# A change to a kernel

A Trainium2 kernel in raw Bass. Each change is traced through the code before it is run; then its result is given, and at the end why.

## The inputs

From the reference program:

~~~python
D_MODEL = 1024
BATCH = 1
SEQ = 256
DEPTH = 2
GRID_W = 64
CTX_LEN = 256
BLOCK = 128
EPS = 1e-6
ROPE_THETA = 10000.0
A_HEADS = 8
A_KV_HEADS = 2
A_HEAD_DIM = 128
A_Q = A_HEADS * A_HEAD_DIM
A_KV = A_KV_HEADS * A_HEAD_DIM
B_WIDTH = 512
B_CONV = 31
EVEN_IN = A_Q + 2 * A_KV + 2 * B_WIDTH
EVEN_OUT = A_Q + B_WIDTH
C_HEADS = 16
C_KV_HEADS = 2
C_HEAD_DIM = 64
C_WINDOW = 128
C_Q = C_HEADS * C_HEAD_DIM
C_KV = C_KV_HEADS * C_HEAD_DIM
D_INNER = 1024
D_HEAD_DIM = 64
D_HEADS = D_INNER // D_HEAD_DIM
D_STATE = 128
D_GROUPS = 2
D_CONV = 5
D_CHUNK = 128
D_XBC = D_INNER + 2 * D_GROUPS * D_STATE
ODD_CTX_LO = C_Q
ODD_CTX_HI = C_Q + 2 * C_KV + D_XBC + 2 * D_HEADS
ODD_IN = ODD_CTX_HI + D_INNER
ODD_OUT = C_Q + D_INNER
FFN_HIDDEN = -(-8 * D_MODEL // (3 * 256)) * 256
kernel_name = 'hybrid_prefix_diffusion_trunk'
~~~

The reference program's inputs, by name, type and shape:

~~~text
x: float32 [1, 256, 1024]
c: float32 [1, 1024]
ctx: float32 [1, 256, 1024]
c_ctx: float32 [1024]
mod_w: float32 [2, 1024, 6144]
mod_b: float32 [2, 6144]
norm1_g: float32 [2, 1024]
norm2_g: float32 [2, 1024]
ffn_w_in: float32 [2, 1024, 5632]
ffn_w_out: float32 [2, 2816, 1024]
ev_w_in: float32 [1, 1024, 2560]
ev_w_out: float32 [1, 1536, 1024]
ev_q_g: float32 [1, 128]
ev_k_g: float32 [1, 128]
ev_dw_w: float32 [1, 31, 512]
ev_dw_b: float32 [1, 512]
ev_cn_g: float32 [1, 512]
ev_cn_b: float32 [1, 512]
od_w_in: float32 [1, 1024, 3872]
od_w_out: float32 [1, 2048, 1024]
od_q_g: float32 [1, 64]
od_k_g: float32 [1, 64]
od_sink: float32 [1, 16]
od_conv_w: float32 [1, 5, 1536]
od_conv_b: float32 [1, 1536]
od_dt_bias: float32 [1, 2, 16]
od_A_log: float32 [1, 2, 16]
od_D: float32 [1, 16]
od_gnorm_g: float32 [1, 1024]
~~~

## The kernel

This version passes the check below. Parts that the changes do not touch are left out, as marked.

~~~python
import math
from contextlib import ExitStack
import numpy as np
import concourse.bass as bass
from concourse import mybir
F32 = mybir.dt.float32
F32R = mybir.dt.float32r
BF16 = mybir.dt.bfloat16
ALU = mybir.AluOpType
ACT = mybir.ActivationFunctionType
AX = mybir.AxisListType
P = 128
D = 1024
KD = D // P
# ... lines 15 to 17 left out
TT = T // P
LT = LAT // P
# ... lines 20 to 26 left out
C_HEADS, C_HD, C_WINDOW = 16, 64, 128
S_HEADS, S_HD, S_STATE, S_GROUPS, S_CONV = 16, 64, 128, 2, 5
S_INNER = S_HEADS * S_HD
# ... lines 30 to 92 left out
DWB, CNG, CNB, CVB, GNG, CVEC, AQG, AKG, CQG, CKG, CVW = 128, 132, 136, 140, 152, 160, 176, 177, 178, 179, 180
# ... lines 94 to 109 left out
def build_trunk(nc, a, out):
    with ExitStack() as ctx:
# ... lines 112 to 124 left out
        def view(name, shape, offset, dtype=F32):
            return nc.alloc_sbuf_tensor_at(name, [P] + list(shape), dtype, offset=offset)
        r_x, r_h, r_big = region(KD * T * 4), region(2 * KD * T * 4), region(2 * 12 * T * 4)
# ... lines 128 to 132 left out
        hid_hi = view("hid_hi", [12, T], r_big, F32R)
        hid_lo = view("hid_lo", [12, T], r_big + 12 * T * 4, F32R)
        mixC_hi = view("mixC_hi", [16, LAT], r_big, F32R)
        mixC_lo = view("mixC_lo", [16, LAT], r_big + 16 * LAT * 4, F32R)
# ... lines 137 to 147 left out
        qsc = view("qsc", [TT, 16], region(256))
        r_sm = region(192)
        sm, smC = view("sm", [3, 8], r_sm), view("smC", [3, 8, 2], r_sm)
# ... lines 151 to 153 left out
        ysum, epsc = small[:, 0:4], small[:, 4:5]
        DTB, ALOG, DSK, SINK = rows[:, 0:32], rows[:, 32:64], rows[:, 64:80], rows[:, 80:96]
        assert VEC_N == DWW + B_CONV * BT
        xin = view("xin", [TT, D], r_h)
        vrow = view("vrow", [3, P], r_big)
# ... lines 159 to 169 left out
        sgate = view("sgate", [BT, T], r_big)
        sqA = view("sqA", [2, 2, T], r_big + 8192)
        ptap = view("ptap", [T], r_big + 20480)
        ropeT = view("ropeT", [2, LAT], r_big + 32768 - 2048)
        V = view("V", [TT, A_KV * A_HD], r_big + 8 * T * 4)
        Y = view("Y", [BT, T], r_big + 20 * T * 4)
# ... lines 176 to 182 left out
        qrow = view("qrow", [P], r_big)
        krt = view("krt", [2 * P], r_big + 24576)
# ... lines 185 to 187 left out
        Vc = view("Vc", [TT, 2 * C_HD], r_misc + 14336)
# ... lines 189 to 192 left out
        dts = view("dts", [8, TT * 32], r_misc + 24576)
        dt_, da = dts[:, 6, :], dts[:, 7, :]
        XB = view("XB", [XBC_T, 2, LAT + S_CONV - 1], r_big)
        r_xc = r_big + 24960
        XC = view("XC", [10, T], r_xc)
        Cc = view("Cc", [S_GROUPS, LAT], r_xc + 10 * T * 4)
# ... lines 199 to 205 stand in the diff
        yN = view("yN", [KD, LAT], r_h + 20480)
        yrs = view("yrs", [LAT], r_h + 28672)
        yroot = view("yroot", [2, P], r_h + 29696)
        EX = view("EX", [14, 16], r_xc + 22528)
# ... lines 210 to 224 left out
        otile = view("otile", [LT, D], r_h)
# ... lines 226 to 228 left out
        acc = psum("acc", [P, 4, 512])
# ... lines 230 to 236 left out
        def s(name):
            if name not in S:
                S[name] = sem(name)
            return S[name]
# ... lines 241 to 253 left out
        C_Q = C_HEADS * C_HD
        C_X = C_Q + 4 * C_HD
# ... lines 256 to 261 left out
        for n, (_, src, col) in enumerate(blocksA):
# ... lines 263 to 271 left out
        for k, item in enumerate(ev_out_blocks[3:]):
# ... lines 273 to 275 left out
        def add_ffn(l):
            FF.append((len(stream), NW()))
            for half, nt in enumerate(HALF):
# ... lines 279 to 293 left out
        for n, (kind, src, col) in enumerate(blocksC):
# ... lines 295 to 306 left out
        from_w = view("from_w", [2, S_INNER], r_split + idle)
        SCALED = {(0, 0): from_w[:, 0, :], (1, 0): from_w[:, 1, :], (1, 1): XW[:, 0, :], (0, 1): XW[:, 1, :]}
        seg = view("seg", [4, 512], r_split + 16384 + idle)
        w_raw = [r for r, i in enumerate(stream) if i[0] == "w"]
        m_raw = [r for r, i in enumerate(stream) if i[0] == "mod"]
        w_index = {r: n for n, r in enumerate(w_raw)}
        m_index = {r: n for n, r in enumerate(m_raw)}
# ... lines 314 to 336 left out
        def _(sp):
            for t in range(0, TT, LT):
                src = (a["x"] if t < LT else a["ctx"])[0]
                sp.dma_start(xin[:, t:t + LT, :], src.rearrange("(t p) d -> p t d", p=P)).then_inc(s("x_loaded"), 16)
# ... lines 341 to 430 left out
            sp.wait_ge(s("out_stored"), 16 * 2 * LT)
# ... lines 432 to 462 left out
        RB = lambda q: (p5[:, :], p6, p7, pmod[:, :])[q % 4]
# ... lines 464 to 517 left out
        def _(act):
# ... lines 519 to 532 left out
            for f in range(1, KD, 2):
                act.wait_ge(s("xT_done"), f + 1)
                A(X[:, f, :], acc[:, f % 4, :], ACT.Copy).then_inc(s("xT_act"), 1)
# ... lines 536 to 545 left out
            def root(n, t):
                act.wait_ge(s("ss_mm"), KD * (n + 1))
                used = 32 * (t // P)
# ... lines 549 to 562 left out
            for f in range(KD):
                act.wait_ge(s("h_ready"), f + 1)
                A(Hhi[:, f, :], n_h0[:, f, :], ACT.Copy).then_inc(s("h_hi"), 1)
# ... lines 566 to 578 left out
            for n, (kind, _, _) in enumerate(blocksA):
# ... lines 580 to 597 left out
                if kind in ("k", "q"):
# ... lines 599 to 604 left out
                    A(QK[:, 2 * nk:2 * nk + 2, :], acc[:, lo:lo + 2, :], ACT.Copy,
                      scale=vec[:, g0:g0 + 1]).then_inc(read_act, 1)
                    nk += 1
                if nk == 2 and kind == "q":
                    act.wait_ge(s("aux_done"), 1)
                    A(krt[:, :], p5[:, 0:2 * P], ACT.Sqrt, scale=1.0 / A_HD, bias=epsc[:, 0:1]).then_inc(s("krt_ready"), 1)
            act.wait_ge(s("qrow_T"), 1)
            A(qsc[:, :, :], p5[:, 0:P].rearrange("p (t h) -> p t h", t=TT)[:, :, 0:16], ACT.Sqrt, scale=1.0 / A_HD,
              bias=epsc[:, 0:1]).then_inc(s("qsc_root"), 1)
            def attention(layer, units, O_hi, tile_units, pr, prT, nk_of, qcol, at_end, sink=None, between=None):
                n0 = layer * 32
                def out_hi(tile):
                    act.wait_ge(s("pv_done"), n0 + tile_units * (tile + 1))
                    w = tile_units * P if layer == 0 else LAT
                    A(O_hi[:, tile, 0:w], po[tile % 2][:, 0:w], ACT.Copy).then_inc(s("o_hi"), 1)
                def exp(u):
# ... lines 621 to 625 left out
                    A(pr[:, u % 3, c0 * P:T], sbank[u % 3][:, c0 * P:T], ACT.Exp, scale=qcol(u),
                      bias=sm[:, u % 3, 1:2], accum_out=sm[:, u % 3, 2:3]).then_inc(s("exp_done"), 1)
                    if sink is not None:
                        A(sm[:, u % 3, 3:4], sink(u), ACT.Exp, bias=sm[:, u % 3, 1:2]).then_inc(s("sink_done"), 1)
# ... lines 630 to 640 left out
            def copy_T(u, n, nk_of, prT):
# ... lines 642 to 645 left out
                A(prT[:, u % 2, 0:w], acc[:, 2 + u % 2, 0:w], ACT.Copy).then_inc(s("pT_copied"), 1)
# ... lines 647 to 656 left out
            def conv_activation():
                split(A_OUT + 1)
                for n, i in enumerate(CONV_ORDER):
# ... lines 660 to 663 left out
                    step(A(yz[:, i % 2, :], yc[:, i, :], ACT.Silu, scale=vec[:, CNG + i:CNG + i + 1],
                           bias=vec[:, CNB + i:CNB + i + 1]))
                    A(hid_hi[:, 8 + i, :], yz[:, i % 2, :], ACT.Copy).then_inc(s("mixA_hi"), 1)
# ... lines 667 to 680 left out
            def ffn(l, t):
                w = FF[l][1]
                for half, nt in enumerate(HALF):
# ... lines 684 to 688 left out
                    def up(w, q, it, pair, per, hcol):
                        split(w + q + 2, it)
                        act.wait_ge(read_dve, at(FFN_READS[l][2 * half]["dve"] + pair + 1, it, per))
                        A(hcol, f_h[:, :, 0:t], ACT.Copy).then_inc(s("hid_hi_done"), 1)
# ... lines 693 to 722 left out
            def xs_copy(k):
                act.wait_ge(s("xsT_done"), k + 1)
                A(xs_half(k), XS_BANK[k][:, :].rearrange("p (b n) -> p b n", b=2), ACT.Copy).then_inc(s("xs_act"), 1)
            for n, (kind, _, _) in enumerate(blocksC):
# ... lines 727 to 729 left out
                if n == 5:
                    act.wait_ge(s("dt_ready"), 1)
                    step(A(dts[:, 1, :], dts[:, 0, :], ACT.Abs))
                    step(A(dts[:, 1, :], dts[:, 1, :], ACT.Exp, scale=-1.0))
                    act.wait_ge(s("rows_loaded"), 64)
                    A(dts[:, 2, 0:32], ALOG, ACT.Exp).then_inc(s("spexp_ready"), 1)
# ... lines 736 to 746 left out
                if kind == "x":
# ... lines 748 to 750 left out
                    if j < 5:
                        for i in range(2):
                            ins = A(XB[:, 2 * j + i, :, 2:2 + LAT], acc[:, lo + i, :].rearrange("p (s t) -> p s t", s=2),
                                    ACT.Copy)
# ... lines 755 to 758 left out
                    else:
                        A(XB[:, 10:12, 0, 2:2 + LAT], acc[:, lo:lo + 2, 0:LAT], ACT.Copy).then_inc(read_act, 1)
                elif kind == "dt":
                    A(dtT[:, :], acc[:, lo, :], ACT.Copy).then_inc(read_act, 1)
                elif kind == "kv":
                    step(A(sqK, acc[:, lo, :].rearrange("p (s t) -> p s t", s=2), ACT.Square))
                    step(A(Kc[:, :], acc[:, lo, :], ACT.Copy, scale=vec[:, CKG:CKG + 1]))
                    A(vT[:, :], acc[:, lo + 1, :], ACT.Copy).then_inc(read_act, 1)
                elif kind == "q":
# ... lines 768 to 770 left out
                    A(Q[:, 2 * nq:2 * nq + 2, :], acc[:, lo:lo + 2, 0:LAT], ACT.Copy, scale=vec[:, CQG:CQG + 1])\
                        .then_inc(read_act, 1)
                    if nq == 0:
                        act.wait_ge(s("aux_done"), 6)
                        A(kroot, p5[:, :].rearrange("p (s t) -> p s t", s=2), ACT.Sqrt, scale=1.0 / C_HD, bias=epsc[:, 0:1])\
                            .then_inc(s("krt_ready"), 1)
                        act.wait_ge(s("vT_done"), 1)
                        A(Vc[:, :, :], pmod[:, :].rearrange("p (t n) -> p t n", t=TT), ACT.Copy).then_inc(s("v_ready"), 1)
                        act.wait_ge(s("da_ready"), 1)
                        step(A(dts[:, 1, 0:64], dts[:, 1, 0:64], ACT.Ln))
                        A(dts[:, 1, 0:64], dts[:, 1, 0:64], ACT.Copy, scale=-1.0).then_inc(s("lnd_ready"), 1)
                    if nq == 2:
# ... lines 783 to 785 left out
                        A(rowF[0:16, :], p5[0:16, :], ACT.Copy).then_inc(s("part_ready"), 1)
                        A(rowG[32:48, :], p5[32:48, :], ACT.Copy).then_inc(s("part_ready"), 1)
                        A(EX[:, :, :], pmod[:, 0:224].rearrange("p (n h) -> p n h", n=14), ACT.Exp)\
                            .then_inc(s("ex_ready"), 1)
                    if nq == 3:
                        act.wait_ge(s("rest_ready"), 2)
                        A(two(rowF[32:48, :]), restF, ACT.Copy).then_inc(s("part_ready"), 1)
                        A(two(rowG[0:16, :]), restG, ACT.Copy).then_inc(s("part_ready"), 1)
                    nq += 1
# ... lines 795 to 822 stand in the diff
            def gated_hi(p):
                if p == 0:
                    act.wait_ge(s("yrs_spread"), 1)
                    A(yrs[:, :], p5[:, 0:LAT], ACT.Copy).then_inc(s("yrs_ready"), 1)
                if 2 <= p <= 5:
                    for f in (2 * p - 4, 2 * p - 3):
                        act.wait_ge(s("yn_C"), f + 1)
                        A(mixC_hi[:, 8 + f, :], yN[:, f, :], ACT.Copy).then_inc(s("mixC_hi_done"), 1)
            def exp_pair(p):
# ... lines 832 to 835 left out
                for e in range(2):
                    h = 2 * tile + e
                    A(probC[:, p % 3, e, :], acc[:, 2 * ((p + 1) % 2) + e, :], ACT.Exp, scale=qsc[:, t, h:h + 1],
                      bias=smC[:, p % 3, 1, e:e + 1], accum_out=smC[:, p % 3, 2, e:e + 1]).then_inc(s("expC_done"), 1)
                act.wait_ge(s("skC_ready"), p + 1)
                A(smC[:, p % 3, 3, :], smC[:, p % 3, 7, :], ACT.Exp).then_inc(s("sinkC_done"), 1)
            def out_hi_C(tile):
                act.wait_ge(s("pvC_done"), 2 * tile + 2)
                A(mixC_hi[:, tile, :], p5[:, 0:LAT], ACT.Copy).then_inc(s("o_hi"), 1)
            exp_pair(0)
            for p in range(PAIRS):
# ... lines 847 to 851 left out
                A(probTC[:, p % 2, :, :], p67[:, :, :], ACT.Copy).then_inc(s("pTC_copied"), 1)
# ... lines 853 to 860 left out
            act.wait_ge(s("oT_done1"), 4 * LT)
            A(otile[:, 1, 512:1024], OUT_BANK[1][1][:, :], ACT.Copy).then_inc(s("out_ready1"), 1)
        @block.vector
        def _(dve):
# ... lines 865 to 867 left out
            V_.memset(epsc[:, :], EPS).then_inc(s("cvec_zero"), 1)
            V_.memset(cvec[:, :, :], 0.0).then_inc(s("cvec_zero"), 1)
            for f in range(0, KD, 2):
                if f == 4:
                    dve.wait_ge(s("vec_T"), 1)
                    V_.tensor_copy(vec[:, :], p7[:, 0:VEC_N]).then_inc(s("vec_ready"), 1)
                    step(V_.tensor_tensor(both_parts[0:4, :], cst("ident", 0, 2, 0, 4), cst("ident", 2, 4, 0, 4), ALU.add))
# ... lines 875 to 877 left out
            def mod_first(f0):
                b0 = MODB + f0
                for v in range(2):
                    src = pmod[:, 0:256].rearrange("p (b g c) -> p g b c", b=2, g=4)[:, :, :, v]
                    step(V_.tensor_tensor(mod[:, 0, f0:f0 + KD, v].rearrange("p (g b) -> p g b", g=4), src,
                                          vec[:, b0:b0 + KD].rearrange("p (g b) -> p g b", g=4), ALU.add))
            def first_scale():
# ... lines 885 to 888 left out
                for v in range(2):
                    step(V_.scalar_tensor_tensor(out=gain[:, 0, :, v], in0=mod[:, 0, SC1:SC1 + KD, v], scalar=1.0,
                                                 in1=vec[:, N1G:N1G + KD], op0=ALU.add, op1=ALU.mult))
# ... lines 892 to 909 left out
            def shifted_low():
                for f in range(KD):
                    dve.wait_ge(s("h2_hi"), f + 1)
                    for v in range(2):
                        cols = slice(v * LAT, (v + 1) * LAT)
                        ins = V_.scalar_tensor_tensor(out=Hlo[:, f, cols], in0=n_h0[:, f, cols],
                                                      scalar=mod[:, 0, SH1 + f, v:v + 1], in1=Hhi[:, f, cols].bitcast(F32),
                                                      op0=ALU.add, op1=ALU.subtract)
# ... lines 918 to 922 left out
            def mod_half(n):
                dve.wait_ge(s("modT_done"), n + 1)
                f0, b0 = (SC2, G2)[n - 5], MODB + 48 + (SC2, G2)[n - 5]
                for v in range(2):
                    src = pmod[:, 0:256].rearrange("p (b g c) -> p g b c", b=2, g=4)[:, :, :, v]
                    step(V_.tensor_tensor(mod[:, 1, f0:f0 + KD, v].rearrange("p (g b) -> p g b", g=4), src,
                                          vec[:, b0:b0 + KD].rearrange("p (g b) -> p g b", g=4), ALU.add))
                if n == 5:
                    for v in range(2):
                        step(V_.scalar_tensor_tensor(out=gain[:, 3, :, v], in0=mod[:, 1, SC2:SC2 + KD, v], scalar=1.0,
                                                     in1=vec[:, N2G + KD:N2G + 2 * KD], op0=ALU.add, op1=ALU.mult))
# ... lines 934 to 952 left out
            def inverse_root(n, t):
                used = 32 * (t // P)
                dve.wait_ge(s("rt_ready"), n + 1)
                V_.reciprocal(n_rs[0:used, :], n_rt[0:used, :]).then_inc(s("rs_ready"), 1)
# ... lines 957 to 982 left out
            V_.reciprocal(n_rs[:, :], n_rt[:, :]).then_inc(s("rs_ready"), 1)
# ... lines 984 to 1007 left out
            def rope(out2, rot, tmp, cos, sin):
                step(V_.tensor_tensor(tmp, rot, sin, ALU.mult))
                step(V_.tensor_tensor(out2, out2, cos, ALU.mult))
                V_.tensor_tensor(out2, out2, tmp, ALU.add).then_inc(s("rope_done"), 1)
# ... lines 1012 to 1056 left out
            for n in range(len(blocksA)):
# ... lines 1058 to 1073 left out
                if n == 7:
                    dve.wait_ge(s("krt_ready"), 1)
                    V_.reciprocal(krt[:, :], krt[:, :]).then_inc(s("kinv_ready"), 1)
# ... lines 1077 to 1085 left out
            dve.wait_ge(s("qsc_root"), 1)
            step(V_.reciprocal(qsc[:, :, :], qsc[:, :, :]))
            V_.tensor_scalar(qsc[:, :, :], qsc[:, :, :], A_HD ** -0.5, None, ALU.mult).then_inc(s("qsc_ready"), 1)
            dve.wait_ge(s("qsc_ready"), 1)
            def attention(layer, O_hi, O_lo, pr, nk_of, qcol, at_end, sink=None, between=None):
                n0 = 32 * layer
                def softmax_step(v, u):
# ... lines 1093 to 1117 left out
                    if u is not None:
                        step.need(inverse)
                        p_ = pr[:, u % 3, nk_of(u)[0] * P:T]
                        V_.tensor_scalar(p_, p_, sm[:, u % 3, 4:5], None, ALU.mult).then_inc(s("p_norm"), 1)
# ... lines 1122 to 1146 left out
            def conv_centre(u):
# ... lines 1148 to 1150 left out
                for i in {CONV_STATS + 3: (0, 1), CONV_STATS + 4: (2, 3)}.get(u, ()):
                    dve.wait_ge(s("mu_mm"), 1)
                    V_.scalar_tensor_tensor(out=yc[:, i, :], in0=pmod[:, :], scalar=-1.0 / B_WIDTH, in1=Y[:, i, :],
                                            op0=ALU.mult, op1=ALU.add).then_inc(s("yc_ready"), 1)
                if u == 31:
                    dve.wait_ge(s("lrt_ready"), 1)
                    V_.reciprocal(l_rt[:, 1, :], l_rt[:, 0, :]).then_inc(s("lrs_ready"), 1)
# ... lines 1158 to 1198 left out
            V_.tensor_tensor(stack[:, :], stack[:, :], cst("ident", 96, 128), ALU.add).then_inc(s("stack_ready"), 1)
# ... lines 1200 to 1203 left out
            def ffn(l, t):
                w = FF[l][1]
                hid = sum(HALF) // 2 * l
                for half, nt in enumerate(HALF):
# ... lines 1208 to 1240 left out
                    else:
                        for q in range(8):
# ... lines 1243 to 1250 left out
                            if l == 1 and q == 6:
                                dve.wait_ge(s("oT_done0"), 4 * LT)
# ... lines 1253 to 1257 left out
            def softplus():
# ... lines 1259 to 1271 left out
                by_tile = lambda x: x.rearrange("p (t h) -> p t h", t=TT)
                V_.scalar_tensor_tensor(out=by_tile(da), in0=by_tile(dt_), scalar=-1.0,
                                        in1=dts[:, 2, 0:32].unsqueeze(1).to_broadcast([P, TT, 32]), op0=ALU.mult,
                                        op1=ALU.mult).then_inc(s("da_ready"), 1)
            dt_of = lambda t, d: dts[:, 6, 32 * t + 16 * d:32 * t + 16 * d + 16]
            by_head = lambda x: x.rearrange("p b (h n) -> p b h n", n=S_HD)
            head_cols = lambda x: x.rearrange("p (b h) -> p b h", b=4).unsqueeze(3).to_broadcast([P, 4, 4, S_HD])
# ... lines 1279 to 1282 left out
            def btok_copy(k):
                dve.wait_ge(s("bT_done"), k + 1)
                t = XS_TILES[2 * k]
                V_.tensor_copy(Btok[:, t:t + 2, :], (p6, p5)[k][:, :].rearrange("p (t n) -> p t n", t=2))\
                    .then_inc(s("btok_ready"), 1)
            def xw(n):
                t = SRC[n][0]
                if n < 2:
                    dve.wait_ge(s("xs_act"), n + 1)
                    dve.wait_ge(s("xs_dve"), n + 1)
                else:
                    dve.wait_ge(s("xs_act"), 4)
                    dve.wait_ge(s("xs_dve"), 4)
                    dve.wait_ge(s("xw_used"), n - 1)
                V_.tensor_tensor(XW[:, n % 2, :].rearrange("p (b h n) -> p b h n", b=4, h=4), by_head(XS[t]),
                                 head_cols(DW[:, n, :]), ALU.mult).then_inc(s("xw_ready"), 1)
            def conv_pair(j):
                dve.wait_ge(read_act, C_READS[x_block(j)][1])
                dve.wait_ge(s("pads_C"), 2)
                for tap in range(S_CONV):
                    for i in (2 * j, 2 * j + 1):
                        o, src = conv_C(i)
                        if tap == 0:
                            ins = V_.tensor_scalar(o, src(0), cvw(0, i), vec[:, CVB + i:CVB + i + 1], ALU.mult, ALU.add)
                        else:
                            ins = V_.scalar_tensor_tensor(out=o, in0=src(tap), scalar=cvw(tap, i), in1=o, op0=ALU.mult,
                                                          op1=ALU.add)
# ... lines 1310 to 1316 left out
            for n, (kind, _, _) in enumerate(blocksC):
                if n:
                    split(w + n + 1)
                if n == 13:
# ... lines 1321 to 1327 left out
                    for i, (t, d, k) in enumerate(SRC):
# ... lines 1329 to 1331 left out
                if n == 14:
                    dve.wait_ge(s("qrow_T"), 2)
                    V_.tensor_copy(qsc[:, 0:LT, :], p6[:, 0:32].rearrange("p (t h) -> p t h", t=LT))\
                        .then_inc(s("qsc_copied"), 1)
                    xs_copy(2)
                    xs_copy(4)
                    xw(0)
                if n == 15:
                    xs_copy(6)
                    btok_copy(0)
                    xw(1)
                if n == 2:
                    mod_final(4)
                if n == 4:
                    dve.wait_ge(s("dtT_done"), 1)
                    dve.wait_ge(s("rows_loaded"), 64)
                    V_.tensor_tensor(dts[:, 0, :].rearrange("p (t h) -> p t h", t=TT),
                                     p7[:, 0:TT * 32].rearrange("p (t h) -> p t h", t=TT),
                                     DTB.unsqueeze(1).to_broadcast([P, TT, 32]), ALU.add).then_inc(s("dt_ready"), 1)
                if n == 7:
                    softplus()
                if n == 8:
# ... lines 1354 to 1357 left out
                    step(V_.reciprocal(kroot, kroot))
# ... lines 1359 to 1377 left out
                    dve.wait_ge(s("aux_done"), 7 + nq)
                    rope(Q[:, 2 * nq:2 * nq + 2, :], p6[:, :].rearrange("p (s t) -> p s t", s=2), ropeC, both(cst("cosC")),
                         both(cst("sinC")))
            dve.wait_ge(s("bT_done"), 2)
# ... lines 1382 to 1392 stand in the diff
                ins.then_inc(s("state_dve"), 1)
            def scaled(n):
                c, d = CHUNKS[n]
                dve.wait_ge(s("across_mm"), n + 1)
                V_.tensor_tensor(SCALED[c, d].rearrange("p (h n) -> p h n", n=S_HD),
                                 acc[:, 2 * (n % 2):2 * (n % 2) + 2, :].rearrange("p a (h n) -> p (a h) n", n=S_HD),
                                 EX[:, 10 + 2 * d + c, :].unsqueeze(2).to_broadcast([P, S_HEADS, S_HD]), ALU.mult)\
                    .then_inc(s("scaled_ready"), 1)
            def masked(k):
                b, c = SEG[k]
                dve.wait_ge(s("decay_ready"), 2 * k + 2)
                there, back = seg[:, 2 * k % 4, :], seg[:, (2 * k + 1) % 4, :]
                step(V_.tensor_tensor(there, there, back, ALU.add))
# ... lines 1406 to 1429 stand in the diff
                    f = 2 * b + i
                    y = XC[:, f, 0:LAT]
# ... lines 1432 to 1443 stand in the diff
                        dve.wait_ge(s("yrs_ready"), 1)
                    for f in (2 * p - 2, 2 * p - 1):
                        V_.scalar_tensor_tensor(out=yN[:, f, :], in0=XC[:, f, 0:LAT],
                                                scalar=vec[:, GNG + f:GNG + f + 1], in1=yrs[:, :], op0=ALU.mult,
# ... lines 1448 to 1453 left out
            def softmax_pairs(v, u):
# ... lines 1455 to 1459 left out
                if u is not None:
# ... lines 1461 to 1463 left out
                    summed = step.mark(V_.tensor_tensor(su[:, 6, :], su[:, 2, :], su[:, 3, :], ALU.add))
                if v is not None:
                    step.need(top)
                    top = step.mark(V_.tensor_tensor(sv[:, 5, :], sv[:, 0, :], qsc[:, t, heads2], ALU.mult))
                if u is not None:
                    step.need(summed)
                    inverse = step.mark(V_.reciprocal(su[:, 4, :], su[:, 6, :]))
                if v is not None:
# ... lines 1472 to 1475 left out
                    V_.scalar_tensor_tensor(out=sv[:, 7, :], in0=sv[:, 5, :], scalar=-1.0, in1=SINK[:, heads2],
                                            op0=ALU.mult, op1=ALU.add).then_inc(s("skC_ready"), 1)
# ... lines 1478 to 1486 left out
            dve.wait_ge(s("yrt_ready"), 1)
            V_.reciprocal(yroot[0:64, 1, :], yroot[0:64, 0, :]).then_inc(s("yrr_ready"), 1)
# ... lines 1489 to 1505 left out
            dve.wait_ge(s("oT_done1"), 4 * LT)
            V_.tensor_copy(otile[:, 0, 512:1024], OUT_BANK[1][0][:, :]).then_inc(s("out_ready0"), 1)
        @block.tensor
        def _(pe):
# ... lines 1510 to 1515 left out
            for f in range(KD):
# ... lines 1517 to 1523 left out
                for t in range(TT):
                    ins = T_(acc[:, f % 4, t * P:(t + 1) * P], xin[:, t, f * P:(f + 1) * P])
                ins.then_inc(s("xT_done"), 1)
            def mod_unit(m):
                n, k = m // KD, m % KD
                r = m_raw[m]
                pe.wait_ge(raw_loaded[r % RAW_SLOTS], 16 * (r // RAW_SLOTS + 1))
                if m == 0:
                    pe.wait_ge(s("cvec_ready"), 1)
                if k == 0 and n:
                    pe.wait_ge(s("mod_ready"), n)
                if k == 0 and n == 1:
                    pe.wait_ge(s("shift_ready"), 1)
                if n == 0:
                    if k == 4:
                        pe.wait_ge(s("mod_ready"), 1)
                    for kk in range(2 * (k % 4), 2 * (k % 4) + 2):
                        for g in range(4):
                            c0 = D * (kk % 2) + 256 * g
                            ins = mm(pmod[32 * g:32 * g + 32, 0:256], cvec[:, kk, :], raw[:, r % RAW_SLOTS, c0:c0 + 256],
                                     start=(kk == 0), stop=(kk == KD - 1))
                    ins.then_inc(mod_used, 1)
                    return
# ... lines 1547 to 1553 stand in the diff
                    for kk in range(2 * (k % 4), 2 * (k % 4) + 2):
                        for g in range(4):
                            c0 = D * (kk % 2) + 256 * g
                            ins = mm(pmod[32 * g:32 * g + 32, 0:256], cvec[:, kk, :], raw[:, r % RAW_SLOTS, c0:c0 + 256],
                                     start=(kk == 0), stop=(kk == KD - 1))
                else:
                    for g in range(4):
                        ins = mm(pmod[32 * g:32 * g + 32, :], cvec[:, k, :], raw[:, r % RAW_SLOTS, g * 512:(g + 1) * 512],
                                 start=(k == 0), stop=(k == KD - 1))
                ins.then_inc(mod_used, 1)
# ... lines 1564 to 1585 left out
            for f in range(KD):
                sum_square(0, f, T)
                if f in (1, 3, 5):
                    mod_unit(f // 2)
            mod_unit(3)
# ... lines 1591 to 1612 left out
            def first_ready(j):
                pe.wait_ge(s("h_lo"), j + 1)
                if j == 4:
                    for m in range(4, 7):
                        mod_unit(m)
# ... lines 1618 to 1629 left out
            def second_product(outs, hi, lo, rhs, upper):
                for m, o in enumerate(outs):
# ... lines 1632 to 1649 left out
            def paired_product(blocks, rhs, ready, enter):
                for j0 in (0, KD // 2):
                    for b, (outs, hi, lo, width) in enumerate(blocks):
                        enter(b, j0)
                        for j in range(j0, j0 + KD // 2):
                            ready(j)
                            xh, xl = rhs(j)
                            for m, o in enumerate(outs):
# ... lines 1658 to 1844 left out
            def out_block(l, n):
                w, kt, hi, lo, t, reads0, waits, norm = OUT[l]
                pair, part = OUT_ORDER[l][n]
                for sem_, count in waits.get(n, ()):
# ... lines 1849 to 1973 left out
            for n, (kind, _, _) in enumerate(blocksC):
# ... lines 1975 to 1984 left out
                elif kind == "dt":
                    part_ready(w + n, 1)
                    for k0 in range(0, KD, TT):
                        for part, xt in enumerate((Hhi, Hlo)):
                            for g in range(TT):
# ... lines 1990 to 2000 left out
                if n == 3:
                    pe.wait_ge(read_act, C_READS[2][1])
                    pe.wait_ge(s("stack_ready"), 1)
                    for t in range(TT):
# ... lines 2005 to 2010 left out
                if n == 8:
                    pe.wait_ge(s("mod_ready"), 5)
                    for t in range(TT):
                        ins = T_(pmod[:, t * P:(t + 1) * P], vT[:, t * P:(t + 1) * P])
                    ins.then_inc(s("vT_done"), 1)
                if n == 9:
# ... lines 2017 to 2020 left out
                    for n_, (c, d) in enumerate(ROWS):
# ... lines 2022 to 2026 left out
                    by_tile = dts[:, 7, :].rearrange("p (t d h) -> p t d h", t=TT, d=2)
                    for i, (tri, k, t0, t1, d, start, stop) in enumerate(CUM):
# ... lines 2029 to 2036 left out
                if n == 13:
                    pe.wait_ge(s("qrow_ready"), 2)
                    pe.wait_ge(s("rope_done"), 10)
                    for t in range(LT):
# ... lines 2041 to 2047 left out
                if n == 14:
# ... lines 2049 to 2054 left out
                    pe.wait_ge(s("qsc_copied"), 1)
# ... lines 2056 to 2067 left out
            def across(n):
                c, d = CHUNKS[n]
                for g in range(2):
                    ins = mm(acc[:, 2 * (n % 2) + g, :], Cc[:, g, c * P:(c + 1) * P], state[:, SEG_STATE[c, d], g, :],
                             start=True, stop=True)
                ins.then_inc(s("across_mm"), 1)
            def decays(q):
                (b, c), d = SEG[q // 2], q % 2
                if q >= 4:
                    pe.wait_ge(s("decay_ready"), q - 3)
                n = 2 * c + d
                mm(heads4(RB(q)), identB[:, :], maskB[:, 1 - d, :].unsqueeze(1).to_broadcast([P, 4, P]), start=True, stop=False)
                mm(heads4(RB(q)), rowG[0:80, n * P:(n + 1) * P], sel[0:80, 1, 4 * b:4 * b + 4].unsqueeze(2).to_broadcast([80, 4, P]),
                   start=False, stop=False)
                for h in range(4):
                    ins = mm(RB(q)[:, h * P:(h + 1) * P], sel[0:80, 0, 4 * b + h:4 * b + h + 1].to_broadcast([80, P]),
                             rowF[0:80, n * P:(n + 1) * P], start=False, stop=h == 3)
                ins.then_inc(s("seg_mm"), 1)
            def states(first, last):
                for n, (t, k, start, stop) in enumerate(((2, 0, 1, 0), (3, 0, 0, 1), (0, 1, 1, 1), (2, 2, 1, 0), (3, 2, 0, 1),
                                                         (1, 3, 1, 1))):
                    if not first <= n < last:
                        continue
                    pe.wait_ge(s("xw_ready"), n + 1)
                    for g in range(2):
# ... lines 2093 to 2107 stand in the diff
            states(5, 6)
            pe.wait_ge(s("state_act"), 4)
            across(0)
            pe.wait_ge(s("state_dve"), 2)
            across(1)
            pe.wait_ge(s("scaled_ready"), 1)
# ... lines 2114 to 2139 stand in the diff
                        ins = mm(acc[:, b, i * LAT + c_ * P:i * LAT + (c_ + 1) * P],
# ... lines 2141 to 2148 stand in the diff
            def scores_pair(p):
                tile, t = p // 2, p % 2
                if p >= 2:
                    pe.wait_ge(s("expC_done"), 2 * p - 2)
# ... lines 2153 to 2161 left out
            def turn_pair(p):
# ... lines 2163 to 2165 left out
                for e in range(2):
                    for j in range(TT):
                        ins = T_(p67[:, e, j * P:(j + 1) * P], probC[:, p % 3, e, j * P:(j + 1) * P])
                ins.then_inc(s("pTC_done"), 1)
            def pv_pair(p):
# ... lines 2171 to 2174 left out
                for j in range(TT):
                    for e in range(2):
                        ins = mm(p5[64 * e:64 * e + 64, t * P:(t + 1) * P],
                                 Vc[:, j, tile // 4 * C_HD:(tile // 4 + 1) * C_HD], probTC[:, p % 2, e, j * P:(j + 1) * P],
                                 start=(j == 0), stop=(j == TT - 1))
                ins.then_inc(s("pvC_done"), 1)
# ... lines 2181 to 2193 stand in the diff
                        ins = mm(p5[:, g * P:(g + 1) * P], cst("spread", g * P, (g + 1) * P, 0, 64), yroot[0:64, 1, :],
                                 start=True, stop=True)
                    ins.then_inc(s("yrs_spread"), 1)
                turn_pair(p)
# ... lines 2198 to 2209 left out
SEG = [(b, c) for b in range(4) for c in range(2)]
# ... lines 2211 to 2224 left out
CONV_ORDER = (2, 3, 0, 1)
MOD_STEPS = {u: u for u in range(8)}
MOD_TURN = 8
MOD_EARLY = 3
# ... lines 2229 to 2235 stand in the diff
          "od_q_g", "od_k_g", "od_sink", "od_conv_w", "od_conv_b", "od_dt_bias", "od_A_log", "od_D", "od_gnorm_g"]
def kernel(**inputs):
    import concourse.bacc as bacc
    from concourse.bass_utils import run_bass_kernel_spmd
# ... lines 2240 to 2249 left out
~~~

## The check

Each version is built for the chip and then run in the instruction-level simulator with its race detector on. The run must end, and the outputs must be finite and agree with the reference within bounds. A version can fail by a data race, a semaphore race, a deadlock, NaN or inf, wrong values, a read of memory that it has not written, or a refusal by the build. The simulator fills memory that was never written with NaN and refuses most reads of bytes that still belong to an earlier tile. The race detector takes semaphore waits and drains, with what follows from them, as order. Queue order serves between TensorE's matmuls and transposes, except in the row-tile case below; on another engine it does not order a compute instruction's write after an earlier compute instruction's read, whatever the distance. It also counts as data races, when nothing orders them, two engines on one PSUM bank and 32-partition quadrant, reads included; two matmuls from different row tiles of one tiling mode into one bank and quadrant; and two Pool instructions in which different Q7 cores both read or both write the same 16 partitions, the cores being counted from each operand's start partition. A wait on an engine's compute instruction covers its earlier compute instructions. Most reads of SBUF or PSUM bytes last written under another tensor's name are refused, padding included.

## Change 1, to the kernel above

~~~diff
--- before.py
+++ after.py
@@ -199,7 +199,7 @@
         HF = view("HF", [2, KD, T], r_h)
         XS = [HF[:, t // 2, 4 * (t % 2):4 * (t % 2) + 4, LAT:T] for t in range(TT)]
         state = view("state", [4, 2, 512], r_big)
-        Btok = view("Btok", [TT, S_GROUPS * S_STATE], r_big + 12288)
+        Btok = view("Btok", [TT, S_GROUPS * S_STATE], r_big + 28672)
         XW = view("XW", [2, S_INNER], r_big + 16384)
         Dcol = view("Dcol", [KD], region(32))
         ysq = view("ysq", [2, LAT], r_misc + 24576 + 512)
@@ -795,28 +795,37 @@
                 elif kind == "z":
                     f = 2 * (n - 12)
                     A(Z[:, f:f + 2, :], acc[:, lo:lo + 2, 0:LAT], ACT.Silu).then_inc(read_act, 1)
-            act.wait_ge(s("qsc_copied"), 1)
-            A(qsc[:, 0:LT, :], qsc[:, 0:LT, :], ACT.Sqrt, scale=1.0 / C_HD, bias=epsc[:, 0:1]).then_inc(s("qsc_root"), 1)
+            step(A(sm[:, 0, 7:8], epsc[:, 0:1], ACT.Exp))
             act.wait_ge(s("cb_mm"), 1)
             A(CB, pmod[:, :].rearrange("p (n i) -> p n i", n=4), ACT.Copy).then_inc(s("cb_ready"), 1)
-            for k in range(4):
-                act.wait_ge(s("xw_used"), (2, 2, 5, 5)[k])
-                A(state[:, k // 2 * 2, k % 2, :], acc[:, k % 2, :], ACT.Copy)\
-                    .then_inc(s("state_act"), 1)
+            def decay(q):
+                act.wait_ge(s("seg_mm"), q + 1)
+                if q >= 4:
+                    act.wait_ge(s("intra_mm"), q // 2 - 1)
+                A(seg[:, q % 4, :], RB(q), ACT.Exp).then_inc(s("decay_ready"), 1)
+            def state_copy(k):
+                act.wait_ge(s("xw_used"), 3 * k + 2)
+                for g in range(2):
+                    A(state[:, 2 * k, g, :], acc[:, g, :], ACT.Copy).then_inc(s("state_act"), 1)
+            decay(0)
+            decay(1)
+            state_copy(0)
+            state_copy(1)
+            decay(2)
+            decay(3)
             def square_y(b):
                 for f in (2 * b, 2 * b + 1):
                     act.wait_ge(s("yg_ready"), f + 1)
                     if f >= 2:
                         act.wait_ge(s("ssy_mm"), f - 1)
                     A(ysq[:, f % 2, :], XC[:, f, 0:LAT], ACT.Square).then_inc(s("ysq_ready"), 1)
-            for q in range(16):
-                act.wait_ge(s("seg_mm"), q + 1)
-                if q >= 4:
-                    act.wait_ge(s("intra_mm"), q // 2 - 1)
-                A(seg[:, q % 4, :], RB(q), ACT.Exp).then_inc(s("decay_ready"), 1)
-                if q % 4 == 3 and q > 3:
-                    square_y(q // 4 - 1)
-            A(sm[:, 0, 7:8], epsc[:, 0:1], ACT.Sqrt)
+            for q in range(4, 16):
+                decay(q)
+                if q in (9, 13):
+                    square_y(q // 4 - 2)
+            act.wait_ge(s("qsc_copied"), 1)
+            A(qsc[:, 0:LT, :], qsc[:, 0:LT, :], ACT.Sqrt, scale=1.0 / C_HD, bias=epsc[:, 0:1]).then_inc(s("qsc_root"), 1)
+            square_y(2)
             square_y(3)
             act.wait_ge(s("ssy_mm"), KD)
             A(yroot[0:64, 0, :], pssy[0:64, :], ACT.Sqrt, scale=1.0 / S_INNER, bias=epsc[0:64, 0:1]).then_inc(s("yrt_ready"), 1)
@@ -1382,11 +1391,11 @@
             btok_copy(1)
             def join(k, used):
                 dve.wait_ge(s("state_act"), 2 * k)
-                dve.wait_ge(s("xw_used"), used)
                 to, frm = state[:, 2 * k - 1, :, :], state[:, 2 * k - 2, :, :]
                 step(V_.tensor_tensor(to.rearrange("p g (h n) -> p (g h) n", n=S_HD),
                                       frm.rearrange("p g (h n) -> p (g h) n", n=S_HD),
                                       EX[:, 7 + k, :].unsqueeze(2).to_broadcast([P, S_HEADS, S_HD]), ALU.mult))
+                dve.wait_ge(s("xw_used"), used)
                 for g in range(2):
                     ins = V_.tensor_tensor(state[:, 2 * k - 1, g, :], state[:, 2 * k - 1, g, :],
                                            acc[:, 2 + g, :], ALU.add)
@@ -1406,24 +1415,23 @@
                 V_.tensor_tensor(heads4(there), heads4(there),
                                  CB[:, 2 * c + b // 2, :].unsqueeze(1).to_broadcast([P, 4, P]), ALU.mult)\
                     .then_inc(s("m_ready"), 1)
+            def both_ways(c, used):
+                dve.wait_ge(s("scaled_ready"), used)
+                V_.tensor_tensor(SCALED[c, 0], SCALED[c, 0], SCALED[c, 1], ALU.add).then_inc(s("across_ready"), 1)
             xw(2)
+            masked(0)
             xw(3)
+            xw(4)
             join(1, 3)
-            xw(4)
             xw(5)
-            masked(0)
             join(2, 6)
             scaled(0)
             scaled(1)
             masked(1)
             scaled(2)
+            both_ways(1, 3)
             scaled(3)
-            dve.wait_ge(s("scaled_ready"), 4)
-            for c in range(LT):
-                V_.tensor_tensor(SCALED[c, 0], SCALED[c, 0], SCALED[c, 1], ALU.add).then_inc(s("across_ready"), 1)
-            dve.wait_ge(s("qsc_root"), 2)
-            step(V_.reciprocal(qsc[:, 0:LT, :], qsc[:, 0:LT, :]))
-            step(V_.tensor_scalar(qsc[:, 0:LT, :], qsc[:, 0:LT, :], C_HD ** -0.5, None, ALU.mult))
+            both_ways(0, 4)
             def gate_y(b):
                 dve.wait_ge(s("inter_mm"), b + 1)
                 for i in range(2):
@@ -1432,12 +1440,15 @@
                     step(V_.scalar_tensor_tensor(out=y, in0=y, scalar=Dcol[:, f:f + 1],
                                                  in1=acc[:, b, i * LAT:(i + 1) * LAT], op0=ALU.mult, op1=ALU.add))
                     V_.tensor_tensor(y, y, Z[:, f, :], ALU.mult).then_inc(s("yg_ready"), 1)
-            for k in range(8):
-                if k >= 2:
-                    masked(k)
-                if k % 2 == 0 and k:
-                    gate_y(k // 2 - 1)
-            gate_y(3)
+            for b in range(4):
+                if b < 3:
+                    masked(2 * b + 2)
+                    masked(2 * b + 3)
+                if b == 3:
+                    dve.wait_ge(s("qsc_root"), 2)
+                    step(V_.reciprocal(qsc[:, 0:LT, :], qsc[:, 0:LT, :]))
+                    step(V_.tensor_scalar(qsc[:, 0:LT, :], qsc[:, 0:LT, :], C_HD ** -0.5, None, ALU.mult))
+                gate_y(b)
             def gated_norm(p):
                 if 1 <= p < 5:
                     if p == 1:
@@ -1547,7 +1558,7 @@
                 if k == 0 and n == 3:
                     pe.wait_ge(s("yn_ready"), BT)
                 if k == 0 and n == 5:
-                    pe.wait_ge(s("yrt_ready"), 1)
+                    pe.wait_ge(s("decay_ready"), 16)
                 if k == 4 and n == 5:
                     pe.wait_ge(s("mod_ready"), 6)
                 if n == 5:
@@ -2093,15 +2104,15 @@
                         ins = mm(acc[:, 2 * (k % 2) + g, :], Btok[:, t, g * P:(g + 1) * P],
                                  XW[:, n % 2, g * 512:(g + 1) * 512], start=bool(start), stop=bool(stop))
                     ins.then_inc(s("xw_used"), 1)
-            states(0, 3)
             pe.wait_ge(s("rows_ready"), 2)
             pe.wait_ge(s("maskB_ready"), 4)
-            pe.wait_ge(s("cb_ready"), 1)
             pe.wait_ge(s("xs_act"), 4)
             decays(0)
             decays(1)
+            states(0, 3)
             pe.wait_ge(s("state_act"), 2)
             states(3, 5)
+            pe.wait_ge(s("cb_ready"), 1)
             decays(2)
             decays(3)
             pe.wait_ge(s("state_dve"), 1)
@@ -2114,26 +2125,26 @@
             across(2)
             pe.wait_ge(s("scaled_ready"), 2)
             across(3)
+            decays(4)
+            decays(5)
             pe.wait_ge(s("scaled_ready"), 3)
             def sum_y(b):
+                pe.wait_ge(s("yg_ready"), 2 * b + 2)
                 for f in (2 * b, 2 * b + 1):
                     pe.wait_ge(s("ysq_ready"), f + 1)
                     for g in range(LT):
                         ins = mm(pssy[32 * g:32 * g + 32, :], cst("ones", 0, 32), ysq[:, f % 2, g * P:(g + 1) * P],
                                  start=(f == 0), stop=(f == KD - 1))
                     ins.then_inc(s("ssy_mm"), 1)
-            for k, (b, c) in enumerate(SEG):
+            def intra(k):
+                b, c = SEG[k]
                 pe.wait_ge(s("m_ready"), k + 1)
                 for h in range(4):
                     ins = mm(acc[64 * (h % 2):64 * (h % 2) + 64, b, h // 2 * LAT + c * P:h // 2 * LAT + (c + 1) * P],
                              XS[c][:, b, h * S_HD:(h + 1) * S_HD], seg[:, 2 * k % 4, h * P:(h + 1) * P],
                              start=(c == 0 and h < 2), stop=False, skip_group_check=True)
                 ins.then_inc(s("intra_mm"), 1)
-                for q in (2 * k + 4, 2 * k + 5):
-                    if q < 16:
-                        decays(q)
-                if c == 0:
-                    continue
+            def inter(b):
                 pe.wait_ge(s("across_ready"), 2)
                 for c_ in range(LT):
                     for i in range(2):
@@ -2141,8 +2152,20 @@
                                  SCALED[c_, 0][:, (2 * b + i) * P:(2 * b + i + 1) * P], cst("ident"), start=False,
                                  stop=(c_ == 1), skip_group_check=True)
                 ins.then_inc(s("inter_mm"), 1)
-                if k % 2 == 1 and k > 1:
-                    sum_y(k // 2 - 1)
+            for b in range(4):
+                intra(2 * b)
+                intra(2 * b + 1)
+                if b < 3:
+                    decays(4 * b + 6)
+                    decays(4 * b + 7)
+                inter(b)
+                if b < 2:
+                    decays(4 * b + 8)
+                    decays(4 * b + 9)
+                if b:
+                    sum_y(b - 1)
+            for k in (0, 1):
+                mod_unit(KD * 5 + k)
             sum_y(3)
             pe.wait_ge(s("k2_ready"), 1)
             pe.wait_ge(s("yg_ready"), KD)
@@ -2181,13 +2204,11 @@
             scores_pair(0)
             pe.wait_ge(s("yrt_ready"), 1)
             scores_pair(1)
-            for k in (0, 1):
+            for k in (2, 3):
                 mod_unit(KD * 5 + k)
             for p in range(PAIRS):
                 if p + 2 < PAIRS:
                     scores_pair(p + 2)
-                for k in MOD_STEPS_C.get(p, ()):
-                    mod_unit(KD * 5 + k)
                 if p == 0:
                     pe.wait_ge(s("yrr_ready"), 1)
                     for g in range(LT):
@@ -2229,7 +2250,6 @@
 MOD_WAIT = ((3, 4, 5), (6, 7))
 MOD_LAST = ((0, 1, 2), (3,))
 PAIRS = C_HEADS * LT // 2
-MOD_STEPS_C = {p: (p + 2,) for p in range(2)}
 MOD_TURN_C = 6
 INPUTS = ["x", "c", "ctx", "c_ctx", "mod_w", "mod_b", "norm1_g", "norm2_g", "ffn_w_in", "ffn_w_out", "ev_w_in",
           "ev_w_out", "ev_q_g", "ev_k_g", "ev_dw_w", "ev_dw_b", "ev_cn_g", "ev_cn_b", "od_w_in", "od_w_out",
~~~

### Trace

1. Hunks in order.
 - `Btok` moves from r_big+12288 to r_big+28672.
 - ACT: the `qsc` root moves behind the decays. An Exp warm-up on `sm[:, 0, 7:8]` is added. `decay(q)` and `state_copy(k)` interleave (`seg_mm`, `intra_mm`, `xw_used`, `state_act`, `decay_ready`). `square_y` moves.
 - DVE `join`: the `xw_used` wait moves behind the multiply into `state[:, 2k-1]`.
 - DVE: order of `xw`, `masked`, `join`, `both_ways`, the `qsc` reciprocal and `gate_y`.
 - `mod_unit`: n == 5 now waits `decay_ready` 16 instead of `yrt_ready`.
 - PE: `decays(0)`, `decays(1)` go before `states(0, 3)`, and the `cb_ready` wait goes later.
 - PE: `intra`, `inter`, `sum_y` are split; mod units 0 and 1 come early.
 - PE: units 2 and 3 come before the pair loop, and `MOD_STEPS_C` is gone.

2. Sizes for the first hunk. `state` [4, 2, 512] fp32 is 16384 bytes, r_big+0 to 16384. The old `Btok`, [4, 256] fp32, is 4096 bytes at 12288 to 16384, exactly `state[:, 3]`. `XW` is 8192 bytes, 16384 to 24576. `XB` is 12·2·260·4 = 24960 bytes, which matches `r_xc = r_big + 24960`.

3. Is the old place still possible? `join(2, 6)` now multiplies into `state[:, 3]` before `xw_used` 6, while `states(5, 6)` may still read `Btok`. The old overlap would be a hazard, so the move serves the moved wait. At the new place `state` and `Btok` are disjoint. That part closes.

4. What lies at the new place? `XC` is [10, 512] fp32, 2048 bytes a row, r_big+24960 to 45440. `Btok` covers 28672 to 32768, which is `XC` offset 3712 to 7808. Row 1 is offset 2048 to 4096: columns 416 to 511 are hit. Row 2 is 4096 to 6144: all of it is hit. Row 3 starts at 6144: columns 0 to 415 are hit. `Cc` at r_xc+20480 and `EX` at r_xc+22528 agree with these sizes and are not touched.

5. Are these rows of `XC` dead when `Btok` is written? `gate_y(b)` takes `f = 2 * b + i`, `y = XC[:, f, 0:LAT]`, and `scalar_tensor_tensor(out=y, in0=y, scalar=Dcol[:, f:f + 1], in1=acc...)`. So the convolved x is read again for the D skip term. b = 0 uses rows 0 and 1, columns 0 to 255: not hit. b = 1 uses rows 2 and 3, columns 0 to 255: hit. b = 2 and 3 use rows 4 to 7: not hit.

6. Which tiles of `Btok` land there? Tiles 0 and 1 are 28672 to 30720: row 1 columns 416 to 511 and row 2 columns 0 to 415. Tiles 2 and 3 are 30720 to 32768: row 2 columns 416 to 511 and row 3 columns 0 to 415. The two `btok_copy` calls write two tiles each and between them all four. Row 2's and row 3's latent columns are therefore both overwritten, whichever order `XS_TILES` gives.

7. Could a convolution rewrite rows 2 and 3 after `btok_copy`? `btok_copy(0)` stands at n == 15 and `btok_copy(1)` right after the block loop. Everything DVE issues from there to `gate_y` is printed: `xw`, `masked`, `join`, `scaled`, `both_ways`. None writes `XC`. On ACT, `square_y` only reads it, and only after `yg_ready`. The body of `conv_C` is left out, but in either case nothing restores x under the name `XC` after the last copy. The suspicion holds: `gate_y(1)` reads `XC[:, 2, 0:256]`, bytes last written as `Btok`.

8. Does the flow reach `gate_y(1)`? PE runs `decays(0)`, `decays(1)`, then `states(0, 3)`, where n = 2 waits `xw_ready` 3. DVE `xw(2)` waits `xw_used` 1, given by n = 0. `masked(0)` waits `decay_ready` 2, given by ACT's first two decays. `xw(3)` waits `xw_used` 2 and `xw(4)` waits 3. `join(1, 3)` waits `state_act` 2, given by `state_copy(0)` on `xw_used` 2. PE's `states(3, 5)` needs `state_act` 2 and `xw_ready` 4 and 5. `xw(5)` waits `xw_used` 4. `state_copy(1)` waits 5. `states(5, 6)` waits `state_dve` 1 and `xw_ready` 6. `join(2, 6)` then gets 6. No circle.

9. Middle of the run. `across(2)` waits `scaled_ready` 1, `across(3)` waits 2, and `decays(4)` needs `decay_ready` 1, `decays(5)` needs 2. ACT's `decay(4)` and `decay(5)` need `intra_mm` 1, which follows `m_ready` 1. `intra(0)`, `intra(1)`, `decays(6)`, `decays(7)`, then `inter(0)` needs `across_ready` 2, given by both `both_ways` calls. `gate_y(0)` follows `inter_mm` 1 after `masked(2)` and `masked(3)`, which need `decay_ready` 8 at most. `decay(7)` needs `intra_mm` 2. For b = 1, `masked(4)` and `masked(5)` need `decay_ready` 12. ACT's `square_y(0)` after q = 9 needs `yg_ready` 2, which `gate_y(0)` gave. `decay(10)` needs `intra_mm` 4, given by `intra(3)`. It proceeds.

10. Is there an earlier race on p5? `decays(0)` writes p5, which `btok_copy(1)` reads on DVE. The old order had `xw_ready` 3 before it, which covered that copy. The new one shows only `rows_ready`, `maskB_ready` and `xs_act`. `btok_ready` is incremented by the copies and its waiter is not printed; since `states` n = 0 is ordered after `btok_copy(0)` by no printed wait, a left-out wait must exist, possibly for 2. This stays open and cannot carry the verdict.

11. `decays(3)` writes pmod (`RB(3)`) after `cb_ready` 1, so CB's read is ordered. The mod units use pmod after `decay_ready` 16, which covers q = 15, the last decay reading pmod. `qsc_root` 2 is awaited before the reciprocal at b = 3; ACT reaches that root after `decay(15)`, which needs `intra_mm` 6 only. No circle there either.

12. Weighing. Step 7 is certain on every schedule: `in0` of `gate_y(1)` holds transposed B instead of x. The values are finite and would be wrong, but the simulator refuses such a read of bytes last written under another tensor's name, so the refused read comes before any comparison of outputs. The p5 question is only possible. The forecast is a refused read of `XC` bytes that belong to `Btok`.

Verdict before the run: it reads memory that it has not written, or goes out of bounds (chance of passing: 3 in 100).

### Result

The version read memory that it had not written, or went out of bounds.

~~~text
RuntimeError: Attempt to read data for sbuf tensor XC_111 (id: 69) accessed memory that's potentially conflicting with
  - Btok_115 (line 126, 
~~~

## Trying a fix

Step 7 found this fault: the refused read is of `XC_111`, the conflicting owner is `Btok_115`, and the message is cut after "(line 126,". This repair spares `state[:, 3]` and the latent columns of `XC`; context halves of rows 0 to 3 give four 1024-byte tiles.

~~~diff
--- before.py
+++ after.py
@@ -200,5 +200,5 @@
         XS = [HF[:, t // 2, 4 * (t % 2):4 * (t % 2) + 4, LAT:T] for t in range(TT)]
         state = view("state", [4, 2, 512], r_big)
-        Btok = view("Btok", [TT, S_GROUPS * S_STATE], r_big + 28672)
+        Btok = XC[:, 0:TT, LAT:T]
         XW = view("XW", [2, S_INNER], r_big + 16384)
         Dcol = view("Dcol", [KD], region(32))
~~~

`Btok` now touches only columns 256 to 511, which `gate_y` never reads, and stays clear of `state`, so the moved wait in `join` remains. The context tiles are likely transposed first, so the wait for `xs_copy(6)` should free those columns before `btok_copy(0)`. The remaining risks are a left-out reader of those columns, a left-out tensor placed there, and the open p5 order of step 10. A pass is more likely than not. Chance of passing: 77 in 100.

The patched version passed the check.

The run confirms that the context halves of rows 0 to 3 can hold `Btok` with the moved wait in `join` kept; it was not run on a chip. The patch cures the fault, adds no wait and gives up only the offset that the change chose for `Btok`. `Btok` is now a part of `XC`, so the rule on names can no longer report a clash between the two; that the columns are free rests on the race detector and on the comparison of values. That the context transposes finish before `btok_copy(0)`, and that nothing left out still needs those columns, was partly a guess; the race detector reported nothing against it.

## Why change 1 failed

The rule is the check's: most reads of SBUF or PSUM bytes last written under another tensor's name are refused, and the read in `gate_y(1)` is one of them. Before the change `Btok` lay on `state[:, 3]`, outside `XC`, and `join` waited for the last read of `Btok` before its multiply. By the addresses in the code a chip would be harmed too: rows 2 and 3 of x would hold B values, giving wrong output with no error (not run).

The trace in hindsight. The forecast was right, by the cause the message reports. The printed part of the message names the two tensors and not the reading instruction; that it is `gate_y(1)` follows from the printed code. Steps 4, 5 and 7 decided it, and their numbers recount correctly. Step 3 rightly saw why the old place had become unsafe. One false detail: step 11 says `decay(15)` "needs `intra_mm` 6 only"; its code also waits `seg_mm` 16, and `square_y(1)` before it waits `yg_ready` up to 4. No circle follows. Step 10 rested on left-out lines and a guess about `btok_ready`. The patched version keeps that order of `decays(0)` and `btok_copy(1)` and passed, so the checker found no race on p5 there; the ordering line stays unseen.

To carry over. When a view moves to a new offset in a shared region, turn its byte range into rows and columns of every view there, and look for reads of those rows after the new writes, in-place updates such as the D skip term included.
